# A change to a kernel

A Trainium2 kernel in raw Bass for eight cores. Each change is traced through the code before it is run; then its result is given, and at the end why.

## The inputs

From the reference program:

~~~python
D_MODEL = 1024
BATCH = 4
SEQ = 4096
DEPTH = 4
CHUNK = 64
N_A_LAYERS = DEPTH // 2
N_B_LAYERS = DEPTH - N_A_LAYERS
GMLP_BLOCK = 128
GMLP_WIDTH = D_MODEL
GMLP_GROUPS = 8
GMLP_GROUP_DIM = GMLP_WIDTH // GMLP_GROUPS
ATTN_HEADS = 16
HEAD_DIM = D_MODEL // ATTN_HEADS
LEFT_CHUNKS = 8
BAND_CHUNKS = LEFT_CHUNKS + 1
BAND = BAND_CHUNKS * CHUNK
REL_CLIP = 256
FFN_HIDDEN = 4 * D_MODEL
RMS_EPS = 1e-6
LN_EPS = 1e-5
NEG_INF = -1e30
def setup_inputs(seed: int = 0) -> dict:
    key = jax.random.key(seed)
    ks = jax.random.split(key, 16)
    nrm = jax.random.normal
    D, W, G, H = D_MODEL, GMLP_WIDTH, GMLP_GROUPS, ATTN_HEADS
    return {
        "x": nrm(ks[0], (BATCH, SEQ, D), jnp.float32),
        "norm_g": 1.0 + 0.1 * nrm(ks[1], (DEPTH, 4, D), jnp.float32),
        "a_w_in": nrm(ks[2], (N_A_LAYERS, D, 2 * W), jnp.float32) * D ** -0.5,
        "a_ln_g": 1.0 + 0.1 * nrm(ks[3], (N_A_LAYERS, W), jnp.float32),
        "a_ln_b": 0.02 * nrm(ks[4], (N_A_LAYERS, W), jnp.float32),
        "a_w_s": nrm(ks[5], (N_A_LAYERS, G, GMLP_BLOCK, GMLP_BLOCK), jnp.float32) * GMLP_BLOCK ** -0.5,
        "a_b_s": 1.0 + 0.1 * nrm(ks[6], (N_A_LAYERS, G, GMLP_BLOCK), jnp.float32),
        "a_w_out": nrm(ks[7], (N_A_LAYERS, W, D), jnp.float32) * W ** -0.5,
        "kv_norm_g": 1.0 + 0.1 * nrm(ks[8], (D,), jnp.float32),
        "w_k": nrm(ks[9], (D, D), jnp.float32) * D ** -0.5,
        "w_v": nrm(ks[10], (D, D), jnp.float32) * D ** -0.5,
        "b_w_q": nrm(ks[11], (N_B_LAYERS, D, D), jnp.float32) * D ** -0.5,
        "b_rel_bias": 0.5 * nrm(ks[12], (N_B_LAYERS, H, 2 * REL_CLIP + 1), jnp.float32),
        "b_w_o": nrm(ks[13], (N_B_LAYERS, D, D), jnp.float32) * D ** -0.5,
        "w_up": nrm(ks[14], (DEPTH, D, FFN_HIDDEN), jnp.float32) * D ** -0.5,
        "w_down": nrm(ks[15], (DEPTH, FFN_HIDDEN, D), jnp.float32) * FFN_HIDDEN ** -0.5,
    }
~~~

## The kernel

This version passes the check below. Parts that the changes do not touch are left out, as marked.

~~~python
from contextlib import ExitStack
import numpy as np
import concourse.bass as bass
import concourse.mybir as mybir
from concourse.bass_utils import run_bass_kernel_spmd
F32 = mybir.dt.float32
BF16 = mybir.dt.bfloat16
I32 = mybir.dt.int32
AF = mybir.ActivationFunctionType
ALU = mybir.AluOpType
FSLOTS = 3
MSLOTS = 2
RMS_EPS = 1e-6
LN_EPS = 1e-5
MASK = -1e30
HIGH = 3.0e38
TAIL = 2
SLOTS = [
    (None, [("load", 0), ("A", 0, 0)]),
    ((0, 0, 0), [("load", 1), ("A", 1, 0)]),
    ((1, 0, 0), [("A", 0, 1)]),
    ((0, 1, 0), [("A", 1, 1)]),
# ... lines 23 to 41 left out
TILES = [(0, 1, 2, 3), (0, 1), (2, 3)]
def mlp_steps(g, l, p):
    behind = []
    for j in range(32):
        if p:
            yield [("up", g, l, p, j, 0), ("up", g, l, p, j, 1)] + behind
            behind = [("upread", g, l, p, j)]
            continue
        for part in range(2):
            yield [("up", g, l, p, j, part)] + behind
            behind = [("upread", g, l, p, j)] if part else []
    for half in range(2):
        for s in range(4):
            for t in TILES[p]:
                for part in range(2):
                    yield [("down", g, l, p, half, s, t, part)] + behind
                    behind = [("downread", g, l, p, half, t)] if part and s == 3 else []
    yield behind
def prenorm_steps(norm):
    tiles = TILES[norm[3]]
    for t in tiles:
        yield 0.7, ("psq", norm, t)
    yield 0.5, ("pchain", norm, tiles[0], len(tiles))
    yield 0.9, ("phs", norm, tiles[0])
    for i, t in enumerate(tiles[1:]):
        yield (0.1 if i else 0.7), ("phs", norm, t)
        yield 0.6, ("ptr", norm, tiles[i])
    yield 0.7, ("ptr", norm, tiles[-1])
def postmlp_steps(g, l, p):
    yield 1.0, ("fchain", g, l, p)
    for t in TILES[p]:
        yield 0.7, ("fadd", g, l, p, t)
def join_steps(g, l, p, alone=False):
    norm = ("m", g, l, p)
    tiles = TILES[p]
    if alone:
        yield 0.0, ("gate", g, l, p, 0)
    for t in tiles:
        if alone:
            if t < 3:
                yield 0.0, ("gate", g, l, p, t + 1)
            yield 0.0, ("out", g, l, p, t)
        elif l < 2:
            yield (1.0 if t else 2.0), ("gate", g, l, p, t)
            yield 1.6, ("out", g, l, p, t)
        else:
            yield 1.0, ("out", g, l, p, t)
        yield 0.0, ("msq", g, l, p, t)
        yield 0.5, ("mmul", g, l, p, t)
        yield 0.0, ("mchain", g, l, p, t)
        yield 0.0, ("madd", g, l, p, t)
        if t > tiles[0]:
            yield 0.3, ("psq", norm, t - 1)
        if t == tiles[0] + 2:
            yield 0.3, ("pchain", norm, tiles[0], 2)
    if len(tiles) == 4:
        yield 0.3, ("phs", norm, 0)
        yield 0.3, ("phs", norm, 1)
    yield 0.7, ("psq", norm, tiles[-1])
    yield 0.7, ("pchain", norm, tiles[-2], 2)
    if len(tiles) == 4:
        yield 0.3, ("ptr", norm, 0)
    yield 0.3, ("phs", norm, tiles[-2])
    if len(tiles) == 4:
        yield 0.3, ("ptr", norm, 1)
    yield 0.3, ("phs", norm, tiles[-1])
    yield 0.5, ("ptr", norm, tiles[-2])
    yield 0.7, ("ptr", norm, tiles[-1])
def mixer_steps(parts, alone):
    for part in parts:
        kind, g = part[0], part[1]
        if kind == "store":
            yield from postmlp_steps(g, 3, part[2])
            for t in TILES[part[2]]:
# ... lines 116 to 123 left out
        if kind == "A":
# ... lines 125 to 130 left out
            for half in range(2):
                for t in range(4):
                    yield 0.8, ("v", g, l, half, t)
                    if half == 1:
                        yield 0.0, ("bn", g, l, t)
            yield 0.0, ("lnchain", g, l)
            for c in range(8):
                yield 1.0, ("u", g, l, c)
                if c % 2:
                    yield 0.0, ("lnid", g, l, c // 2)
            yield 0.0, ("bsrow", g, l)
            for t in range(4):
                yield 0.5, ("lnadd", g, l, t)
            yield from join_steps(g, l, 0, alone)
        if kind == "KV":
            yield from postmlp_steps(g, 1, 0)
            yield from prenorm_steps(("f", g, 1, 0))
            if g == 0:
                for t in range(4):
                    yield 0.0, ("x", 2, t)
            for c in range(8):
                yield 0.35, ("k", g, c)
            for half in range(2):
                for t in range(4):
                    yield 0.35, ("vv", g, half, t)
        if kind == "B":
            l, p = part[2:]
            tiles = TILES[p]
# ... lines 159 to 161 left out
            for h in range(2):
                yield 0.0, ("bias", g, l, p, h)
            if l == 3:
                yield from postmlp_steps(g, 2, p)
                yield from prenorm_steps(("f", g, 2, p))
            for c in range(8):
                yield 0.35, ("q", g, l, p, c)
            for n in range(items + 3):
                if n < items:
                    yield 0.0, ("S", g, l, p, n)
                    yield 0.0, ("sb", g, l, p, n)
                if n % nt == nt - 1 and n // nt + 2 < 16:
                    yield 0.0, ("bias", g, l, p, n // nt + 2)
                if 0 <= n - 2 < items:
                    yield 0.5, ("T", g, l, p, n - 2)
                if n < items:
                    yield (0.5 if n < 2 else 0.0), ("exp", g, l, p, n)
                if 0 <= n - 3:
                    yield 0.0, ("PV", g, l, p, n - 3)
                    if (n - 3) % 8 == 7:
                        yield 0.0, ("on", g, l, p, (n - 3) // 8)
            for t in tiles:
                yield (0.7 if t == tiles[0] else 0.3), ("oT", g, l, p, t)
            yield from join_steps(g, l, p)
def steps():
    for mlp, parts in SLOTS:
        left = list(mlp_steps(*mlp)) if mlp else []
        mixer = list(mixer_steps(parts, not mlp))
        total = sum(gap for gap, _ in mixer)
        most = 1.0 if any(part[0] == "B" for part in parts) else 1.25
        room = min(most, (len(left) - 2 * TAIL) / 2 / total) if total else 0.0
        if mlp:
            yield ("fgain",) + mlp
        at, done = 0.0, 0
        for gap, step in mixer:
            at += 2 * gap * room
            while done < min(int(at + 0.001), len(left)):
                yield from left[done]
                done += 1
            yield step
        for piece in left[done:]:
            yield from piece
def tcol(t):
    return slice(t * 128, (t + 1) * 128)
def columns(p):
    return slice(TILES[p][0] * 128, TILES[p][-1] * 128 + 128)
def item(p, n):
    return n // len(TILES[p]), TILES[p][n % len(TILES[p])]
def gains_of(norm):
    kind, g, l, p = norm
    if kind == "x":
        return 0, None
    if kind == "m":
        return (l * 4 + 2) * 8, None
    if l == 1:
        return 128, (64 if g >= 1 else None)
    return (l + 1) * 32, None
class Mark:
    def __init__(self, sem, table):
        self.sem, self.table, self.n = sem, table, 0
    def tick(self, *event):
        self.n += 1
        self.table[event] = self.n
        return self.sem, 1
    def at(self, *event):
        return self.sem, self.table.get(event, 1)
def build_program():
    tables = {}
    emit(bass.Bass("TRN2", target_bir_lowering=False, dynamic_dma_scratch_size=4096), tables)
    nc = bass.Bass("TRN2", target_bir_lowering=False, dynamic_dma_scratch_size=4096)
    emit(nc, tables)
    mybir.codegen_inst_isa_subclasses(nc)
    return nc
def emit(nc, tables):
    def dram(name, shape, kind="ExternalInput", dt=F32):
        return nc.dram_tensor(name, list(shape), dt, kind=kind).ap()
    x_d = dram("x", [2560, 1024])
    out_d = dram("out", [2048, 1024], kind="ExternalOutput")
    hm_d = dram("hm", [1, 512])
# ... lines 241 to 245 left out
    wsT_d = dram("wsT", [2, 128, 1024])
# ... lines 247 to 252 left out
    rb_d = dram("rb", [2, 16, 128, 640])
# ... lines 254 to 256 left out
    def sb(name, shape, dt):
        return nc.alloc_sbuf_tensor(name, list(shape), dt)
    hcur = [sb(f"hcur{i}", [128, 4, 1024], F32) for i in range(2)]
    KT = [sb(f"KT{i}", [128, 8, 512], BF16) for i in range(2)]
    VA = [sb(f"VA{i}", [128, 4, 1024], BF16) for i in range(2)]
# ... lines 262 to 269 left out
    L = sb("L", [128, 4160], F32)
# ... lines 271 to 278 left out
    stage = hidT[:, 0:16, :].rearrange("p j t -> p (j t)").bitcast(F32)
# ... lines 280 to 286 left out
    bsrow = L[:, 3072:3584].bitcast(BF16)
    sbias = [L[:, i * 640:(i + 1) * 640] for i in range(2)]
    bias = [L[:, 1280 + i * 640:1280 + (i + 1) * 640] for i in range(2)]
    P = [L[:, 2560 + i * 320:2560 + (i + 1) * 320].bitcast(BF16) for i in range(3)]
    PT = [L[:, 3520 + i * 320:3520 + (i + 1) * 320].bitcast(BF16) for i in range(2)]
    def raw0(lane, t):
        return hnT[lane][:, :, tcol(t)].bitcast(F32)
    def q_odd(g, l):
        return hnT[g % 2] if l == 2 else uT
    def vn(lane, t):
        return hnT[lane][:, 2 * t:2 * t + 2, :].rearrange("p c t -> p (c t)")
    PS = nc.alloc_psum_tensor("PS", [128, 4096], F32)
    def bank(b):
        return PS[:, b * 512:(b + 1) * 512]
    def bankT(b):
        return bank(b).bitcast(BF16).rearrange("p (c t) -> p c t", c=8)
# ... lines 303 to 309 left out
    def pre_cols(norm, t):
        if norm[0] == "m":
            return c_mid[t // 2], t % 2, 2, t // 2 * 2
        return c_pre, t, 4, TILES[norm[3]][0]
    fplan, mplan = [], []
    mlps, mixers, norms = [], [], []
    for step in steps():
# ... lines 317 to 333 left out
    def weights(kind, l, *s):
        if kind == "down":
            return wdn_d[l, 4 * s[0] + s[1]]
        w = {"up": wup_d, "in": win_d, "out": wout_d}[kind][l] if kind in ("up", "in", "out") else \
            {"q": wq_d, "o": wo_d}[kind][l - 2] if kind in ("q", "o") else {"k": wk_d, "v": wv_d}[kind]
        return w[s[0]]
    first = {("f", n): key not in fplan[:n] for n, key in enumerate(fplan)}
    first.update({("m", n): key not in mplan[:n] for n, key in enumerate(mplan)})
    f_kept, m_kept = list(dict.fromkeys(fplan)), list(dict.fromkeys(mplan))
    f_keep = nc.dram_tensor("f_keep", [len(f_kept), 128, 4096], BF16, kind="Internal").ap()
    m_keep = nc.dram_tensor("m_keep", [len(m_kept), 128, 4096], BF16, kind="Internal").ap()
    places = [slab[:, :, :] for slab in fslots + mslots]
    for i in range(2):
        places += [KT[i][:, :, :], VA[i][:, :, :].rearrange("p t (h c) -> p (t h) c", h=2)]
    ring = list(range(FSLOTS)) + list(range(FSLOTS + MSLOTS, len(places)))
    turns = [[] for _ in places]
    for n in range(6):
        turns[FSLOTS + n].append(("m", n))
    for n in range(len(fplan)):
        turns[ring[n % len(ring)] if n < 48 else n % FSLOTS].append(("f", n))
    for n in range(6, len(mplan)):
        turns[FSLOTS + n % MSLOTS].append(("m", n))
    place_of = {s: i for i, mine in enumerate(turns) for s in mine}
    after = {s: t for mine in turns for s, t in zip(mine, mine[1:])}
    def weights_of(s):
        return weights(*(fplan if s[0] == "f" else mplan)[s[1]])
    def kept(s):
        return f_keep[f_kept.index(fplan[s[1]])] if s[0] == "f" else m_keep[m_kept.index(mplan[s[1]])]
    def place(s):
        return places[place_of[s]]
    def flat(s):
        return place(s).rearrange("p a b -> p (a b)")
    def released(step):
        name, at = step[0], step[1:]
        return (name == "up" and at[3] % 4 == 3 and at[4] == 1) or (name == "down" and at[5:] == (TILES[at[2]][-1], 1)) or \
            (name in ("v", "vv") and at[-1] == 3) or (name in ("u", "k", "q") and at[-1] % 4 == 3) or \
            (name == "out" and at[3] == TILES[at[2]][-1])
    norm_before = dict(zip(norms[1:], norms))
# ... lines 372 to 376 left out
    mixer_before = dict(zip(mixers[1:], mixers))
    gmlps = [m[:2] for m in mixers if m[1] < 2]
    gmlp_before = dict(zip(gmlps[1:], gmlps))
    with ExitStack() as es:
        def sem(name):
            return es.enter_context(nc.semaphore(name))
        def mark(name):
            return Mark(sem(name), tables.setdefault(name, {}))
# ... lines 385 to 392 left out
        m_bias = [sem("bias0_in"), sem("bias1_in")]
        m_gT, m_id, m_hm = sem("gT_in"), sem("id_in"), sem("hm_in")
        m_ws = [sem("ws0_in"), sem("ws1_in")]
        p_up, p_down, p_tr = mark("pe_up"), mark("pe_down"), mark("pe_tr")
        p_v, p_u, p_gate, p_out = mark("pe_v"), mark("pe_u"), mark("pe_gate"), mark("pe_out")
# ... lines 398 to 403 left out
        a_k, a_vv, a_q = mark("act_k"), mark("act_vv"), mark("act_q")
        a_exp, a_oT = mark("act_exp"), mark("act_oT")
        d_set, d_self = mark("dve_set"), mark("dve_self")
        d_sqr, d_raw, d_rs, d_fadd, d_hn = mark("dve_sqr"), mark("dve_raw"), mark("dve_rs"), mark("dve_fadd"), mark("dve_hn")
        d_hq = mark("dve_hq")
        d_vn, d_gate, d_mul, d_madd = mark("dve_vn"), mark("dve_gate"), mark("dve_mul"), mark("dve_madd")
        d_sb, d_PT, d_on = mark("dve_sb"), mark("dve_PT"), mark("dve_on")
        block = es.enter_context(nc.Block())
        def arrived(s):
            i = place_of[s]
            mine = turns[i][:turns[i].index(s) + 1]
            casts = sum(first[t] for t in mine)
            return (m_cast[i], 16 * casts) if first[s] else (m_back[i], 16 * (len(mine) - casts))
        def stored(s):
            i = place_of[s]
            return m_stored[i], 16 * sum(first[t] for t in turns[i][:turns[i].index(s) + 1])
        def last_product(step):
            name, at = step[0], step[1:]
            mark = {"up": p_up, "down": p_down, "v": p_v, "vv": p_vv, "u": p_u, "k": p_k, "q": p_q, "out": p_out}[name]
            return mark.at(*(at[:4] if name == "up" else at[:6] if name == "down" else at))
        @block.sync
        def _(sp):
            used = {"f": 0, "m": 0}
            done = {"f": 0, "m": 0}
            def keep(kind):
                s = kind, used[kind]
                used[kind] += 1
                if first[s]:
                    sp.wait_ge(*arrived(s))
                    sp.dma_start(out=kept(s), in_=flat(s)).then_inc(m_stored[place_of[s]], 16)
            def load(kind, step):
                s = kind, done[kind]
                done[kind] += 1
                if s in after and not first[after[s]]:
                    sp.wait_ge(*last_product(step))
                    if first[s]:
                        sp.wait_ge(*stored(s))
                    sp.dma_start(out=flat(after[s]), in_=kept(after[s])).then_inc(m_back[place_of[s]], 16)
            out_done = {}
            for step in steps():
# ... lines 444 to 449 left out
                    keep("f")
                if (name in ("v", "vv") and at[-1] == 0) or (name in ("k", "u", "q") and at[-1] % 4 == 0):
                    keep("m")
                if name == "out" and at[3] == TILES[at[2]][0]:
                    keep("m")
                    keep("m")
                if name == "v" and step[1:] == (0, 0, 0, 0):
                    sp.dma_start(out=stage[0:1, 2176:2688], in_=hm_d[:, :]).then_inc(m_hm, 16)
                    for l in range(2):
                        sp.dma_start(out=stage[:, l * 1024:(l + 1) * 1024], in_=wsT_d[l]).then_inc(m_ws[l], 16)
                if name == "x":
                    g, t = step[1:]
                    lane = g % 2
                    if g == 2:
                        sp.wait_ge(*a_hs.at(("f", 0, 1, 0), t))
                    if g > 2:
                        sp.wait_ge(m_out[lane][t], 16 * out_done[lane])
                    sp.dma_start(out=hcur[lane][:, t, :], in_=x_d[g * 512 + t * 128:g * 512 + (t + 1) * 128, :]).then_inc(m_x[lane][t], 16)
                    if g == 0 and t == 0:
                        sp.dma_start(out=stage[:, 2048:2176], in_=id_d[:, :]).then_inc(m_id, 16)
                        sp.dma_start(out=gT[:, :], in_=gT_d[:, :]).then_inc(m_gT, 16)
                if name == "store":
                    g, p, t = step[1:]
                    lane = g % 2
                    out_done[lane] = (g + 1) // 2 if lane else g // 2
                    sp.wait_ge(*d_fadd.at(g, 3, p, t))
                    sp.dma_start(out=out_d[(g - 1) * 512 + t * 128:(g - 1) * 512 + (t + 1) * 128, :], in_=hcur[lane][:, t, :]).then_inc(m_out[lane][t], 16)
                if name == "fgain":
                    g, l, p = step[1:]
                    if (g, l, p) in mlp_before:
                        before = mlp_before[g, l, p]
                        sp.wait_ge(*d_raw.at(*before, 1, TILES[before[2]][-1]))
                    sp.dma_start(out=gb[1][:, :], in_=ng_d[l * 4 + 3:l * 4 + 4, :].partition_broadcast(128)).then_inc(m_gb[1], 16)
                if name == "mgain":
                    g, l, p = step[1:]
                    if (g, l, p) == mixers[0]:
                        for t in range(4):
                            sp.wait_ge(m_x[0][t], 16)
                    if (g, l, p) in mixer_before:
                        before = mixer_before[g, l, p]
                        sp.wait_ge(*d_mul.at(*before, TILES[before[2]][-1]))
                    sp.dma_start(out=gb[0][:, :], in_=ng_d[l * 4 + 1:l * 4 + 2, :].partition_broadcast(128)).then_inc(m_gb[0], 16)
                if name == "lngain":
                    g, l = step[1:]
                    if (g, l, 0) in mixer_before:
                        sp.wait_ge(*p_out.at(*mixer_before[g, l, 0], 3))
                    sp.dma_start(out=lnt[0], in_=lng_d[l:l + 1, :].partition_broadcast(128)).then_inc(m_ln[0], 16)
                    sp.dma_start(out=lnt[1], in_=lnb_d[l:l + 1, :].partition_broadcast(128)).then_inc(m_ln[1], 16)
                    sp.dma_start(out=bstage, in_=bs_d[l:l + 1, :].partition_broadcast(128)).then_inc(m_bs, 16)
                if name == "bias":
                    g, l, p, h = step[1:]
                    nt = len(TILES[p])
                    if h < 2:
                        before = mixer_before[g, l, p]
                        sp.wait_ge(*p_out.at(*before, TILES[before[2]][-1]))
                    else:
                        sp.wait_ge(*d_sb.at(g, l, p, nt * (h - 2) + nt - 1))
                    sp.dma_start(out=bias[h % 2], in_=rb_d[l - 2, h]).then_inc(m_bias[h % 2], 16)
            for lane in range(2):
                for t in range(4):
                    sp.wait_ge(m_out[lane][t], 16 * out_done[lane])
        @block.gpsimd
        def _(pool):
            done = {"f": 0, "m": 0}
            def cast(s):
                pool.dma_start(out=flat(s), in_=weights_of(s)).then_inc(m_cast[place_of[s]], 16)
            def load(kind, step):
                s = kind, done[kind]
                done[kind] += 1
                if s in after and first[after[s]]:
                    pool.wait_ge(*last_product(step))
                    if first[s]:
                        pool.wait_ge(*stored(s))
                    cast(after[s])
            cast(("m", 0))
            cast(("m", 1))
            for t in range(4):
                pool.wait_ge(m_x[0][t], 16)
            for n in range(2, 6):
                cast(("m", n))
            for n in range(FSLOTS):
                cast(("f", n))
            for step in steps():
                name = step[0]
                if released(step):
                    load("f" if name in ("up", "down") else "m", step)
                    if name == "out":
                        load("m", step)
        @block.tensor
        def _(pe):
            f = m = 0
            held = {}
            def take_f():
                nonlocal f
                pe.wait_ge(*arrived(("f", f)))
                f += 1
                return place(("f", f - 1))
            def take_m():
                nonlocal m
                pe.wait_ge(*arrived(("m", m)))
                m += 1
                return place(("m", m - 1))
            def mm8(out, lhs, rhs):
                for kc in range(8):
                    i = pe.matmul(out, lhsT=lhs(kc), rhs=rhs(kc), start=(kc == 0), stop=(kc == 7))
                return i
            pe.wait_ge(*a_set.at("ident"))
            pe.wait_ge(*d_set.at("start"))
            for step in steps():
                name, at = step[0], step[1:]
                if name == "up":
                    g, l, p, j, part = at
                    cols = columns(p)
                    if part == 0:
# ... lines 564 to 569 left out
                        elif (g, l, p) in mlp_before:
                            before = mlp_before[g, l, p]
                            pe.wait_ge(*(d_raw.at(*before, 1, j) if j in TILES[before[2]] else a_relu.at(*before, 28 + j)))
                    for kc in range(4 * part, 4 * part + 4):
                        i = pe.matmul(bank(j % 4)[:, cols], lhsT=wf[:, kc, tcol(j % 4)], rhs=hnT[g % 2][:, kc, cols], start=(kc == 0), stop=(kc == 7))
# ... lines 575 to 588 left out
                        i = pe.matmul(bank(t), lhsT=hidT[:, 8 * s + kk, tcol(t)], rhs=wf[:, kk, :],
                                      start=(s == 0 and kk == 0), stop=(s == 3 and kk == 7))
                    if part:
                        i.then_inc(*p_down.tick(g, l, p, half, s, t))
                if name == "ptr":
                    norm, t = at
                    b = 4 + (t % 2 if norm[0] == "m" else t)
                    pe.wait_ge(*a_hs.at(norm, t))
                    if norm[0] == "m":
                        if t - 2 in TILES[norm[3]]:
                            pe.wait_ge(*d_hn.at(norm, t - 2))
                    elif norm in norm_before:
                        if norm_before[norm][0] == "m":
                            pe.wait_ge(*d_hn.at(norm_before[norm], TILES[norm_before[norm][3]][-1]))
                        else:
                            pe.wait_ge(*a_vv.at(0, 1, t))
                    for c in range(8):
                        i = pe.transpose(out=bankT(b)[:, c, :], in_=hs[t][:, tcol(c)], identity=ident[:, :])
                    i.then_inc(*p_tr.tick(*at))
                if name == "v":
# ... lines 609 to 611 left out
                    if half == 0:
                        pe.wait_ge(*d_hn.at(("f", g, 0, 0) if l else ("x", g, 0, 0), t))
                    else:
                        pe.wait_ge(*a_v.at(g, l, 0, t))
# ... lines 616 to 674 left out
                if name == "q":
# ... lines 676 to 679 left out
                    if c > 3:
                        pe.wait_ge(*a_q.at(g, l, p, c - 4))
                    elif l == 2 and p == 2:
                        pe.wait_ge(*d_hn.at(("m", g, l, 1), 1))
                        pe.wait_ge(*d_mul.at(g, l, 1, 1))
                    elif l == 2:
                        pe.wait_ge(*a_vv.at(g, 1, c))
                    else:
                        pe.wait_ge(*d_hn.at(("f", g, 2, p), TILES[p][-1]))
                    mm8(bank(4 + c % 4)[:, columns(p)], lambda kc: w[:, kc, tcol(c % 4)], lambda kc: src[:, kc, columns(p)]).then_inc(*p_q.tick(*at))
                if name == "S":
                    g, l, p, n = at
                    h, ti = item(p, n)
                    q = (q_odd(g, l) if h % 2 else qT)[:, h // 2, tcol(ti)]
                    before, here = KT[(g - 1) % 2][:, h // 2, :], KT[g % 2][:, h // 2, :]
                    old = (4 - ti) * 128
                    if n == 0:
                        pe.wait_ge(*a_q.at(g, l, p, 7))
                        pe.wait_ge(*a_set.at("hm"))
                    else:
                        pe.wait_ge(*d_sb.at(g, l, p, n - 1))
                    if g == 1:
                        pe.matmul(scores[:, 0:old], lhsT=ones_row[:, :], rhs=hmrow[:, 0:old], start=True, stop=False)
                    pe.matmul(scores[:, 0:old], lhsT=q, rhs=before[:, ti * 128:512], start=(g > 1), stop=True)
# ... lines 704 to 735 left out
        def _(act):
# ... lines 737 to 739 left out
            for step in steps():
# ... lines 741 to 804 left out
                if name == "msq":
                    g, l, p, t = at
                    act.wait_ge(*p_out.at(*at))
                    act.activation(out=hs[t][:, :], in_=pair67, func=AF.Square, accum_out=c_join[t][:, 0:1]).then_inc(*a_msq.tick(*at))
                if name == "k":
                    g, c = at
                    act.wait_ge(*p_k.at(*at))
                    if c == 0 and g < 2:
                        act.wait_ge(*stored(turns[FSLOTS + MSLOTS + 2 * g][-1]))
                    act.activation(out=KT[g % 2][:, c, :], in_=bank(4 + c % 4), func=AF.Copy).then_inc(*a_k.tick(*at))
                if name == "vv":
                    g, half, t = at
                    act.wait_ge(*p_vv.at(*at))
                    if (half, t) == (0, 0) and g < 2:
                        act.wait_ge(*stored(turns[FSLOTS + MSLOTS + 2 * g + 1][-1]))
                    act.activation(out=VA[g % 2][:, t, half * 512:(half + 1) * 512], in_=bank(4 + t), func=AF.Copy).then_inc(*a_vv.tick(*at))
                if name == "q":
                    g, l, p, c = at
                    act.wait_ge(*p_q.at(*at))
                    act.activation(out=qT[:, c, columns(p)], in_=bank(4 + c % 4)[:, columns(p)], func=AF.Copy, scale=c_q[0])
                    act.activation(out=q_odd(g, l)[:, c, columns(p)], in_=bank(4 + c % 4)[:, columns(p)], func=AF.Copy, scale=c_q[1]).then_inc(*a_q.tick(*at))
                if name == "exp":
                    g, l, p, n = at
                    act.wait_ge(*d_sb.at(*at))
                    if n > 2:
                        act.wait_ge(*p_T.at(g, l, p, n - 3))
                    act.activation(out=P[n % 3], in_=sbias[n % 2], func=AF.Exp, scale=-1.0, bias=c_max[:, n % 4:n % 4 + 1],
                                   accum_out=c_sum[:, n % 16:n % 16 + 1]).then_inc(*a_exp.tick(*at))
                if name == "oT":
                    g, l, p, t = at
                    act.wait_ge(*p_oT.at(*at))
                    act.activation(out=uT[:, :, tcol(t)], in_=bankT(4 + t % 2), func=AF.Copy).then_inc(*a_oT.tick(*at))
        @block.vector
        def _(dve):
            def step_of(instr):
                instr.then_inc(*d_self.tick(d_self.n))
                dve.wait_ge(d_self.sem, d_self.n)
            def rsqrt(x, scale, eps, out, c, *event):
                n = out.shape[-1]
                a, y, p, q = [c[:, i * n:(i + 1) * n] for i in range(4)]
                step_of(dve.tensor_scalar(out=a, in0=x, scalar1=scale, scalar2=eps, op0=ALU.mult, op1=ALU.add))
                step_of(dve.tensor_scalar(out=y.bitcast(I32), in0=a.bitcast(I32), scalar1=-0.5, scalar2=1597463007.0,
                                          op0=ALU.mult, op1=ALU.add))
                step_of(dve.tensor_tensor(out=p, in0=y, in1=y, op=ALU.mult))
                step_of(dve.scalar_tensor_tensor(out=q, in0=p, scalar=-0.5, in1=a, op0=ALU.mult, op1=ALU.mult))
                step_of(dve.scalar_tensor_tensor(out=y, in0=q, scalar=1.5, in1=y, op0=ALU.add, op1=ALU.mult))
                step_of(dve.tensor_tensor(out=p, in0=y, in1=y, op=ALU.mult))
                step_of(dve.scalar_tensor_tensor(out=q, in0=p, scalar=-0.5, in1=a, op0=ALU.mult, op1=ALU.mult))
                dve.scalar_tensor_tensor(out=out, in0=q, scalar=1.5, in1=y, op0=ALU.add, op1=ALU.mult).then_inc(*d_rs.tick(*event))
                dve.wait_ge(*d_rs.at(*event))
# ... lines 855 to 858 left out
            dve.memset(stat[0:64, 200:201], 0.125)
            dve.memset(stat[64:128, 201:202], 0.125).then_inc(*d_set.tick("start"))
            dve.wait_ge(m_gT, 16)
            biases = 0
            for step in steps():
# ... lines 864 to 868 left out
                if name == "downread":
                    g, l, p, half, t = at
                    if t == TILES[p][0] and half == 0:
                        dve.wait_ge(m_gb[1], 16 * (mlps.index((g, l, p)) + 1))
                    dve.wait_ge(*a_fsq.at(*at))
                    if half == 0:
# ... lines 875 to 892 left out
                    norm, t, n = at
                    c, i, places, first = pre_cols(norm, t)
                    dve.wait_ge(*a_psq.at(norm, t + n - 1))
                    rsqrt(c[:, i:i + n], 1.0 / 1024, RMS_EPS, c[:, places + i:places + i + n], c[:, 4 * places:8 * places], norm, first)
                if name == "ptr":
                    norm, t = at
                    b = 4 + (t % 2 if norm[0] == "m" else t)
                    gain, _ = gains_of(norm)
                    dve.wait_ge(*p_tr.at(*at))
                    i = dve.tensor_tensor(out=hnT[norm[1] % 2][:, :, tcol(t)], in0=bankT(b),
                                          in1=gT[:, gain:gain + 8].unsqueeze(2).to_broadcast([128, 8, 128]), op=ALU.mult)
                    i.then_inc(*d_hn.tick(*at))
                if name == "k" and at[1] == 0 and gains_of(("f", at[0], 1, 0))[1] is not None:
                    extra = gains_of(("f", at[0], 1, 0))[1]
                    for t in range(4):
                        dve.tensor_tensor(out=uT[:, :, tcol(t)], in0=bankT(4 + t),
                                          in1=gT[:, extra:extra + 8].unsqueeze(2).to_broadcast([128, 8, 128]), op=ALU.mult).then_inc(*d_hq.tick(at[0], t))
                if name == "bn":
                    g, l, t = at
                    dve.wait_ge(*a_v.at(g, l, 1, t))
                    dve.bn_stats(out=lnstat[t][:, 0:6], in_=vF[:, t, 0:512])
                    step_of(dve.bn_stats(out=lnstat[t][:, 6:12], in_=vF[:, t, 512:1024]))
                    step_of(dve.bn_aggr(out=c_ln[:, 2 * t:2 * t + 2], in_=lnstat[t][:, 0:12]))
                if name == "lnchain":
                    if at == gmlps[0]:
                        for i in range(2):
                            dve.wait_ge(m_ws[i], 16)
                            dve.memset(stage[:, i * 1024:(i + 1) * 1024].rearrange("p (g i) -> p g i", g=8)[64:128, :, 0:64],
                                       0.0).then_inc(*d_set.tick("mask", i))
                    mv = c_ln[:, 0:8].rearrange("p (t two) -> p t two", two=2)
                    rsqrt(mv[:, :, 1], 1.0, LN_EPS, c_ln[:, 8:12], c_ln[:, 16:32], "ln var", *at)
                    dve.scalar_tensor_tensor(out=c_ln[:, 12:16], in0=mv[:, :, 0], scalar=-1.0, in1=c_ln[:, 8:12],
                                             op0=ALU.mult, op1=ALU.mult).then_inc(*d_rs.tick("ln", *at))
                if name == "lnid":
                    g, l, t = at
                    if t == 0:
                        dve.wait_ge(m_ln[0], 16 * (gmlps.index((g, l)) + 1))
                    dve.wait_ge(*a_ln.at(*at))
                    step_of(dve.tensor_tensor(out=vF[:, t, :], in0=vF[:, t, :], in1=lnt[0], op=ALU.mult))
                if name == "lnadd":
                    g, l, t = at
                    if t == 0:
                        dve.wait_ge(m_ln[1], 16 * (gmlps.index((g, l)) + 1))
                        dve.wait_ge(*p_u.at(g, l, 7))
                    dve.tensor_tensor(out=vn(g % 2, t), in0=vF[:, t, :], in1=lnt[1], op=ALU.add).then_inc(*d_vn.tick(*at))
# ... lines 938 to 944 left out
                if name == "mmul":
                    g, l, p, t = at
                    if t == TILES[p][0]:
                        dve.wait_ge(m_gb[0], 16 * (mixers.index((g, l, p)) + 1))
                    if t - 2 in TILES[p]:
                        dve.wait_ge(*d_madd.at(g, l, p, t - 2))
# ... lines 951 to 996 left out
    def panels(w):
        w = f(w)
        n, k, c = w.shape
        return f(w.reshape(n, k // 128, 128, c // 512, 512).transpose(0, 3, 2, 1, 4).reshape(n, c // 512, 128, k * 4))
# ... lines 1001 to 1028 left out
_PROGRAM = []
def run(inputs, trace=False):
    if not _PROGRAM:
        _PROGRAM.append(build_program())
    in_maps = prep_inputs(**inputs)
    res = run_bass_kernel_spmd(_PROGRAM[0], in_maps, core_ids=list(range(8)), trace=trace)
    out = np.empty((4, 4096, 1024), np.float32)
    for c in range(8):
        b, half = c // 2, c % 2
        out[b, half * 2048:(half + 1) * 2048] = res.results[c]["out"]
    return out, res
def kernel(**inputs):
    out, _ = run(inputs)
    return out
~~~

## The check

Each version is built for the chip and then run in the instruction-level simulator with its race detector on. The run must end, and the outputs must be finite and agree with the reference within bounds. A version can fail by a data race, a semaphore race, a deadlock, NaN or inf, wrong values, a read of memory that it has not written, or a refusal by the build. The simulator fills memory that was never written with NaN and refuses most reads of bytes that still belong to an earlier tile.

## Change 1, to the kernel above

~~~diff
--- before.py
+++ after.py
@@ -65,7 +65,7 @@
     yield 0.9, ("phs", norm, tiles[0])
     for i, t in enumerate(tiles[1:]):
         yield (0.1 if i else 0.7), ("phs", norm, t)
-        yield 0.6, ("ptr", norm, tiles[i])
+        yield (0.6 if i else 1.2), ("ptr", norm, tiles[i])
     yield 0.7, ("ptr", norm, tiles[-1])
 def postmlp_steps(g, l, p):
     yield 1.0, ("fchain", g, l, p)
@@ -97,16 +97,20 @@
     if len(tiles) == 4:
         yield 0.3, ("phs", norm, 0)
         yield 0.3, ("phs", norm, 1)
-    yield 0.7, ("psq", norm, tiles[-1])
-    yield 0.7, ("pchain", norm, tiles[-2], 2)
+    yield (0.7 if len(tiles) == 4 else 1.2), ("psq", norm, tiles[-1])
+    yield (0.7 if len(tiles) == 4 else 1.2), ("pchain", norm, tiles[-2], 2)
     if len(tiles) == 4:
         yield 0.3, ("ptr", norm, 0)
-    yield 0.3, ("phs", norm, tiles[-2])
-    if len(tiles) == 4:
+        yield 0.3, ("phs", norm, 2)
         yield 0.3, ("ptr", norm, 1)
-    yield 0.3, ("phs", norm, tiles[-1])
-    yield 0.5, ("ptr", norm, tiles[-2])
-    yield 0.7, ("ptr", norm, tiles[-1])
+        yield 0.3, ("phs", norm, 3)
+        yield 0.8, ("ptr", norm, 2)
+        yield 0.7, ("ptr", norm, 3)
+    else:
+        yield 0.8, ("phs", norm, tiles[0])
+        yield 0.8, ("phs", norm, tiles[1])
+        yield 1.2, ("ptr", norm, tiles[0])
+        yield 1.2, ("ptr", norm, tiles[1])
 def mixer_steps(parts, alone):
     for part in parts:
         kind, g = part[0], part[1]
@@ -134,11 +138,11 @@
                     if half == 1:
                         yield 0.0, ("bn", g, l, t)
             yield 0.0, ("lnchain", g, l)
+            yield 0.0, ("bsrow", g, l)
             for c in range(8):
                 yield 1.0, ("u", g, l, c)
                 if c % 2:
                     yield 0.0, ("lnid", g, l, c // 2)
-            yield 0.0, ("bsrow", g, l)
             for t in range(4):
                 yield 0.5, ("lnadd", g, l, t)
             yield from join_steps(g, l, 0, alone)
@@ -149,7 +153,7 @@
                 for t in range(4):
                     yield 0.0, ("x", 2, t)
             for c in range(8):
-                yield 0.35, ("k", g, c)
+                yield (0.35 if c else 1.8), ("k", g, c)
             for half in range(2):
                 for t in range(4):
                     yield 0.35, ("vv", g, half, t)
@@ -165,7 +169,7 @@
                 yield from postmlp_steps(g, 2, p)
                 yield from prenorm_steps(("f", g, 2, p))
             for c in range(8):
-                yield 0.35, ("q", g, l, p, c)
+                yield (1.2 if c == 0 and l == 3 else 0.35), ("q", g, l, p, c)
             for n in range(items + 3):
                 if n < items:
                     yield 0.0, ("S", g, l, p, n)
@@ -173,7 +177,7 @@
                 if n % nt == nt - 1 and n // nt + 2 < 16:
                     yield 0.0, ("bias", g, l, p, n // nt + 2)
                 if 0 <= n - 2 < items:
-                    yield 0.5, ("T", g, l, p, n - 2)
+                    yield (0.55 if (l, p) == (3, 0) else 0.5), ("T", g, l, p, n - 2)
                 if n < items:
                     yield (0.5 if n < 2 else 0.0), ("exp", g, l, p, n)
                 if 0 <= n - 3:
@@ -181,14 +185,14 @@
                     if (n - 3) % 8 == 7:
                         yield 0.0, ("on", g, l, p, (n - 3) // 8)
             for t in tiles:
-                yield (0.7 if t == tiles[0] else 0.3), ("oT", g, l, p, t)
+                yield (1.2 if t == tiles[0] else 0.3), ("oT", g, l, p, t)
             yield from join_steps(g, l, p)
 def steps():
     for mlp, parts in SLOTS:
         left = list(mlp_steps(*mlp)) if mlp else []
         mixer = list(mixer_steps(parts, not mlp))
         total = sum(gap for gap, _ in mixer)
-        most = 1.0 if any(part[0] == "B" for part in parts) else 1.25
+        most = 1.25
         room = min(most, (len(left) - 2 * TAIL) / 2 / total) if total else 0.0
         if mlp:
             yield ("fgain",) + mlp
@@ -345,14 +349,13 @@
     places = [slab[:, :, :] for slab in fslots + mslots]
     for i in range(2):
         places += [KT[i][:, :, :], VA[i][:, :, :].rearrange("p t (h c) -> p (t h) c", h=2)]
-    ring = list(range(FSLOTS)) + list(range(FSLOTS + MSLOTS, len(places)))
+    f_early, m_early = [0, 1, 2, 5, 6], [3, 4, 7, 8]
+    f_shared, m_shared = 48, mplan.index(("k", None, 0), 28)
     turns = [[] for _ in places]
-    for n in range(6):
-        turns[FSLOTS + n].append(("m", n))
     for n in range(len(fplan)):
-        turns[ring[n % len(ring)] if n < 48 else n % FSLOTS].append(("f", n))
-    for n in range(6, len(mplan)):
-        turns[FSLOTS + n % MSLOTS].append(("m", n))
+        turns[f_early[n % 5] if n < f_shared else n % 3].append(("f", n))
+    for n in range(len(mplan)):
+        turns[m_early[n % 4] if n < m_shared else 3 + n % 2].append(("m", n))
     place_of = {s: i for i, mine in enumerate(turns) for s in mine}
     after = {s: t for mine in turns for s, t in zip(mine, mine[1:])}
     def weights_of(s):
@@ -453,10 +456,6 @@
                 if name == "out" and at[3] == TILES[at[2]][0]:
                     keep("m")
                     keep("m")
-                if name == "v" and step[1:] == (0, 0, 0, 0):
-                    sp.dma_start(out=stage[0:1, 2176:2688], in_=hm_d[:, :]).then_inc(m_hm, 16)
-                    for l in range(2):
-                        sp.dma_start(out=stage[:, l * 1024:(l + 1) * 1024], in_=wsT_d[l]).then_inc(m_ws[l], 16)
                 if name == "x":
                     g, t = step[1:]
                     lane = g % 2
@@ -468,6 +467,10 @@
                     if g == 0 and t == 0:
                         sp.dma_start(out=stage[:, 2048:2176], in_=id_d[:, :]).then_inc(m_id, 16)
                         sp.dma_start(out=gT[:, :], in_=gT_d[:, :]).then_inc(m_gT, 16)
+                    if g == 0 and t == 3:
+                        sp.dma_start(out=stage[0:1, 2176:2688], in_=hm_d[:, :]).then_inc(m_hm, 16)
+                        for l in range(2):
+                            sp.dma_start(out=stage[:, l * 1024:(l + 1) * 1024], in_=wsT_d[l]).then_inc(m_ws[l], 16)
                 if name == "store":
                     g, p, t = step[1:]
                     lane = g % 2
@@ -496,15 +499,6 @@
                     sp.dma_start(out=lnt[0], in_=lng_d[l:l + 1, :].partition_broadcast(128)).then_inc(m_ln[0], 16)
                     sp.dma_start(out=lnt[1], in_=lnb_d[l:l + 1, :].partition_broadcast(128)).then_inc(m_ln[1], 16)
                     sp.dma_start(out=bstage, in_=bs_d[l:l + 1, :].partition_broadcast(128)).then_inc(m_bs, 16)
-                if name == "bias":
-                    g, l, p, h = step[1:]
-                    nt = len(TILES[p])
-                    if h < 2:
-                        before = mixer_before[g, l, p]
-                        sp.wait_ge(*p_out.at(*before, TILES[before[2]][-1]))
-                    else:
-                        sp.wait_ge(*d_sb.at(g, l, p, nt * (h - 2) + nt - 1))
-                    sp.dma_start(out=bias[h % 2], in_=rb_d[l - 2, h]).then_inc(m_bias[h % 2], 16)
             for lane in range(2):
                 for t in range(4):
                     sp.wait_ge(m_out[lane][t], 16 * out_done[lane])
@@ -521,13 +515,11 @@
                     if first[s]:
                         pool.wait_ge(*stored(s))
                     cast(after[s])
-            cast(("m", 0))
-            cast(("m", 1))
             for t in range(4):
                 pool.wait_ge(m_x[0][t], 16)
-            for n in range(2, 6):
+            for n in range(4):
                 cast(("m", n))
-            for n in range(FSLOTS):
+            for n in range(5):
                 cast(("f", n))
             for step in steps():
                 name = step[0]
@@ -592,12 +584,9 @@
                         i.then_inc(*p_down.tick(g, l, p, half, s, t))
                 if name == "ptr":
                     norm, t = at
-                    b = 4 + (t % 2 if norm[0] == "m" else t)
+                    b = 4 + t
                     pe.wait_ge(*a_hs.at(norm, t))
-                    if norm[0] == "m":
-                        if t - 2 in TILES[norm[3]]:
-                            pe.wait_ge(*d_hn.at(norm, t - 2))
-                    elif norm in norm_before:
+                    if norm[0] != "m" and norm in norm_before:
                         if norm_before[norm][0] == "m":
                             pe.wait_ge(*d_hn.at(norm_before[norm], TILES[norm_before[norm][3]][-1]))
                         else:
@@ -694,7 +683,7 @@
                     before, here = KT[(g - 1) % 2][:, h // 2, :], KT[g % 2][:, h // 2, :]
                     old = (4 - ti) * 128
                     if n == 0:
-                        pe.wait_ge(*a_q.at(g, l, p, 7))
+                        pe.wait_ge(*a_q.at(g, l, p, 5))
                         pe.wait_ge(*a_set.at("hm"))
                     else:
                         pe.wait_ge(*d_sb.at(g, l, p, n - 1))
@@ -830,6 +819,15 @@
                         act.wait_ge(*p_T.at(g, l, p, n - 3))
                     act.activation(out=P[n % 3], in_=sbias[n % 2], func=AF.Exp, scale=-1.0, bias=c_max[:, n % 4:n % 4 + 1],
                                    accum_out=c_sum[:, n % 16:n % 16 + 1]).then_inc(*a_exp.tick(*at))
+                if name == "bias":
+                    g, l, p, h = step[1:]
+                    nt = len(TILES[p])
+                    if h < 2:
+                        before = mixer_before[g, l, p]
+                        act.wait_ge(*p_out.at(*before, TILES[before[2]][-1]))
+                    else:
+                        act.wait_ge(*d_sb.at(g, l, p, nt * (h - 2) + nt - 1))
+                    act.dma_start(out=bias[h % 2], in_=rb_d[l - 2, h]).then_inc(m_bias[h % 2], 16)
                 if name == "oT":
                     g, l, p, t = at
                     act.wait_ge(*p_oT.at(*at))
@@ -896,7 +894,7 @@
                     rsqrt(c[:, i:i + n], 1.0 / 1024, RMS_EPS, c[:, places + i:places + i + n], c[:, 4 * places:8 * places], norm, first)
                 if name == "ptr":
                     norm, t = at
-                    b = 4 + (t % 2 if norm[0] == "m" else t)
+                    b = 4 + t
                     gain, _ = gains_of(norm)
                     dve.wait_ge(*p_tr.at(*at))
                     i = dve.tensor_tensor(out=hnT[norm[1] % 2][:, :, tcol(t)], in0=bankT(b),
@@ -909,16 +907,16 @@
                                           in1=gT[:, extra:extra + 8].unsqueeze(2).to_broadcast([128, 8, 128]), op=ALU.mult).then_inc(*d_hq.tick(at[0], t))
                 if name == "bn":
                     g, l, t = at
+                    if (g, l, t) == (0, 0, 0):
+                        for i in range(2):
+                            dve.wait_ge(m_ws[i], 16)
+                            dve.memset(stage[:, i * 1024:(i + 1) * 1024].rearrange("p (g i) -> p g i", g=8)[64:128, :, 0:64],
+                                       0.0).then_inc(*d_set.tick("mask", i))
                     dve.wait_ge(*a_v.at(g, l, 1, t))
                     dve.bn_stats(out=lnstat[t][:, 0:6], in_=vF[:, t, 0:512])
                     step_of(dve.bn_stats(out=lnstat[t][:, 6:12], in_=vF[:, t, 512:1024]))
                     step_of(dve.bn_aggr(out=c_ln[:, 2 * t:2 * t + 2], in_=lnstat[t][:, 0:12]))
                 if name == "lnchain":
-                    if at == gmlps[0]:
-                        for i in range(2):
-                            dve.wait_ge(m_ws[i], 16)
-                            dve.memset(stage[:, i * 1024:(i + 1) * 1024].rearrange("p (g i) -> p g i", g=8)[64:128, :, 0:64],
-                                       0.0).then_inc(*d_set.tick("mask", i))
                     mv = c_ln[:, 0:8].rearrange("p (t two) -> p t two", two=2)
                     rsqrt(mv[:, :, 1], 1.0, LN_EPS, c_ln[:, 8:12], c_ln[:, 16:32], "ln var", *at)
                     dve.scalar_tensor_tensor(out=c_ln[:, 12:16], in0=mv[:, :, 0], scalar=-1.0, in1=c_ln[:, 8:12],
~~~

### Trace

1. Hunks in order.
 - Gaps in prenorm, join, KV, B; `most = 1.25`: interleaving of MLP and mixer steps.
 - `bsrow` step ahead of `u`: writes L[3072:3584].
 - Slab places: five f places [0,1,2,5,6] and four m places [3,4,7,8], until `f_shared`/`m_shared`.
 - Loads of hm and wsT into `stage` move to x t=3.
 - Bias loads move from the SP queue to the ACT queue, same semaphores.
 - First casts: m 0-3, then f 0-4.
 - `ptr` of "m" norms uses bank 4+t; the wait on `d_hn(t-2)` goes.
 - S at n=0 waits for `a_q` 5 instead of 7.
 - Mask memset moves from lnchain to bn (0,0,0).

2. Step order. In the two-tile branch the order stays psq, pchain, phs, phs, ptr, ptr; in the four-tile branch it stays ptr0, phs2, ptr1, phs3, ptr2, ptr3. Every engine walks the same `steps()`, so the gaps only move MLP pieces among mixer pieces.

3. Do banks 6 and 7 collide with the join under `b = 4 + t`? The out products use pair67, which DVE reads in mmul. ptr t=2 waits `a_hs(norm,2)`; that phs follows pchain(norm,2,2), which waits `a_psq(norm,3)`, the square of the row that madd 3 leaves. phs and psq lines are left out, but this dataflow puts mmul 3 before ptr 2. For p=1 the banks are 4 and 5; for p=2 they are 6 and 7, again after psq 3.

4. Who uses banks 6 and 7 next? A following f or x norm waits `d_hn(norm_before, last tile)`, and DVE ticks cover the earlier tiles. q with l=2, p=2 follows p=1, whose m norm touched banks 4 and 5: it waits `d_hn(m,g,2,1),1` and `d_mul(g,2,1,1)`, which covers 4 to 7. q with l=3 waits the f norm's `d_hn`. The dropped t-2 wait guarded bank reuse that no longer exists.

5. S with `a_q` 5. Item 0 reads qT chunk 0, evacuated. c=4 and c=5 sit in banks 4 and 5; c=6 and c=7 in 6 and 7. `scores` is 640 columns wide, so two banks; its definition is left out. If it is banks 4 and 5, those two are read by then. Chunks 6 and 7 are first read by heads 12 to 15, long after T products that need exp results, and ACT issues exp after its q copies. This gives no fault from printed lines.

6. Bias on ACT. At h<2 the wait is `p_out` of the previous mixer, already issued on PE. At h≥2 the wait is `d_sb(nt*(h-2)+nt-1)`, which is d_sb(n) for the n just emitted, and exp n waits on the same value. No cycle appears; DVE still sees the load through `m_bias`.

7. Mask and stage. `dve.wait_ge(m_ws[i], 16)` goes with the memset and stands before bn 0; the loads are issued at x t=3, earlier on SP. The first slot has no MLP, so hidT is not yet in use. bsrow: it formerly ran after lnid and before lnadd; the layout of lnt[0] and bstage is left out, so overlap with lnt[0] cannot be settled here.

8. KT and VA as slab places. Place 5 holds f 3, 8, ..., 43 and place 6 holds f 4, ..., 44. Three MLPs of 16 slabs make 48, and KV 0 follows the third. `m_shared` searches from 28: four A parts take 24, KV 0 takes 24-27, so index 28 is KV 1's k, assuming the left-out key form matches. Places 7 and 8 end with m26 and m27, the vv weights of KV 0. ACT waits `stored(turns[...][-1])`, and PE has finished those products before `p_k(1,0)`.

9. Reloads from kept copies. `load` on SP waits `last_product(step)` and, when `first[s]`, `stored(s)`, where s is the slab being evicted. It then reads `kept(after[s])`. What orders that read after the store that wrote this kept copy? For f: f16 has the key of f0 and follows f11 in place 1. f0's successor f5 was cast after pool waited stored(f0), and PE consumed f5 before f11. That closes f.

10. For m, the uses in A(0,0) are v: m0, m1; u: m2, m3; out: m4, m5. A(1,0) repeats those keys as m6 to m11. m6 goes to `m_early[6 % 4]` = place 7, after m2. At u c=3 SP waits the product of u 3, then `stored(m2)`, which is m_stored[7] ≥ 16. It then reads `m_keep` of m0. m0's store was issued on SP at v(0,0,0,0) and signals m_stored[3].

11. Does another path carry m_stored[3] to SP? Pool waits it at v t=3 of half 0, then casts m4. m4 is first awaited, by SP's keep and by PE, at `out`, after u c=3. Pool's cast of m5 is likewise awaited only at out. u 0-3 consume m2, cast at the start. The first slot has no f steps. None of the printed waits closes it by way of `m_stored[3]` itself. Before the change m6 followed m0 in place 3, and `stored(m0)` was exactly the wait.

12. Do both DMAs sharing the SP queue help? The Trainium skill's DMA page states that completion is not FIFO per issuing engine, and that a DMA reading what an earlier one wrote must wait on its semaphore. So the read of m_keep[0] comes without a wait on `m_stored[3]`. m7, reading m1's copy after waiting only `stored(m3)`, repeats it. m18 (key m12, place 7, after m14) has the same shape.

13. Forecast. The certain gap in the waits is only that the read of m_keep for m6 comes without `m_stored[3]`; it is met in the first slot. Values would probably be right in time, since the store is issued much earlier, so the failure would come as an unordered DRAM access. The doubt is whether the detector orders DMAs of one queue, besides the left-out lines for bsrow and scores.

Verdict before the run: it fails with a data race (chance of passing: 42 in 100).

### Result

The version passed the check. It also gave the right result on a Trainium2 chip.

## Why change 1 passed

A near version failed with a data race:

~~~text
RaceCondition: Single-core race (core 0)
WRITE(KT1) without proper synchronization with prior op READ(KT1) which is PE instruction #3821, but this WRITE is only synchronized with PE instructions through #3816.
Prior Instruction I-5751 :  PE Matmult out=[dt.float32@PS_set+2560:[[4096, 128], [1, 512]]] in=[dt.bfloat16@hnT1_set:[[4096, 128], [1, 512]], dt.bfloat16@KT1_set+128:[[4096, 128], [1, 128]]] start_tensor_calc=True stop_tensor_calc=False tile_size=(128, 128) tile_position=(0, 0) 
Current Instruction I-28586 : ACT Activation out=[dt.bfloat16@KT1_set:[[4096, 128], [1, 512]]] in=[dt.float32@PS_set+2048:[[4096, 128], [1, 512]], 0, 1, 0] func=ActivationFunctionType.Copy  update:S[act_k]++1
~~~

From that version to this one:

~~~diff
--- before.py
+++ after.py
@@ -178,5 +178,5 @@
                     yield 0.0, ("bias", g, l, p, n // nt + 2)
                 if 0 <= n - 2 < items:
-                    yield (0.4 if p else 0.6), ("T", g, l, p, n - 2)
+                    yield (0.55 if (l, p) == (3, 0) else 0.5), ("T", g, l, p, n - 2)
                 if n < items:
                     yield (0.5 if n < 2 else 0.0), ("exp", g, l, p, n)
@@ -193,5 +193,5 @@
         mixer = list(mixer_steps(parts, not mlp))
         total = sum(gap for gap, _ in mixer)
-        most = 1.0 if any(part[0] == "B" for part in parts) else 1.25
+        most = 1.25
         room = min(most, (len(left) - 2 * TAIL) / 2 / total) if total else 0.0
         if mlp:
@@ -351,5 +351,5 @@
         places += [KT[i][:, :, :], VA[i][:, :, :].rearrange("p t (h c) -> p (t h) c", h=2)]
     f_early, m_early = [0, 1, 2, 5, 6], [3, 4, 7, 8]
-    f_shared, m_shared = 48, mplan.index(("v", None, 1), 28)
+    f_shared, m_shared = 48, mplan.index(("k", None, 0), 28)
     turns = [[] for _ in places]
     for n in range(len(fplan)):
~~~

The easiest break is a KV weight slab sitting in the K/V buffer that its own products fill. Places 7 and 8 are KT1 and VA1, and `m_early` lends them to mixer slabs. `m_shared = mplan.index(("k", None, 0), 28)` ends the loan at KV 1's first k slab; from there `3 + n % 2` uses only places 3 and 4. Earlier tenants were consumed by PE products that precede `p_k` for g=1, and PE matmuls complete in program order (TensorE page). Before the first write ACT also waits for `stored(turns[...][-1])`.

The near version searched for `("v", None, 1)`, so KV 1's k slabs kept rotating through `m_early`. Its message shows a matmul with stationary `KT1_set+128` and output `PS_set+2560`, bank 5: a k product of column block 1, its weights in KT1. ACT writes `KT1_set` from `PS_set+2048`, bank 4: chunk 0. `act.wait_ge(*p_k.at(*at))` covers only chunk 0, while chunks 1 to 3 still read that slab: #3821 against #3816. The code and the message decide this. The near version also differs in two pacing lines, which the message does not implicate.

The trace in hindsight. Steps 10 to 12 misled: "None of the printed waits closes it". The missing `m_stored[3]` wait before m6's reload is real on the printed lines. What failed is the verdict drawn from step 13's "certain gap in the waits", that the checker would report this pair, which step 13 itself had left in doubt. The run reported nothing; whether it orders DMAs of one queue is not printed, and a simulator pass or one right chip result does not establish the ordering. The earlier version waits `stored(m0)` for m6.

Step 8 is false where it says "index 28 is KV 1's k". Then the near version would hold k0 in place 3, not KT1. The message needs an index of remainder 2 modulo 4; 34 is likely, after one more six-slab A part. The last tenants of places 7 and 8 are then likely m30 and m31, not "m26 and m27". The step reached the right guard but never asked what follows if a k slab occupies KT1, though `p_k.at(*at)` per chunk and `m_early` show it.

To carry over. When weight slabs borrow a buffer that a later product fills, find the last slab placed there and check that the wait before the first write covers every product reading that slab, not just the product being evacuated. For a copy reloaded by another DMA, name the wait that proves the store complete, and keep the chip's rule apart from what the checker reports.
